# A change to a kernel

A Trainium2 kernel in Tile for eight cores. Each change is traced through the code before it is run; then its result is given, and at the end why.

## The inputs

From the reference program:

~~~python
D_MODEL = 2048
BATCH = 1
SEQ = 256
DEPTH = 1
HEAD_DIM = 64
MOBA_HEADS = 16
MOBA_BLOCK = 256
MOBA_TOPK = 3
MOBA_Q_CHUNK = 128
SWA_Q_HEADS = 16
SWA_KV_HEADS = 4
SWA_WINDOW = 128
SWA_BLOCK = 128
N_GROUPS = 4
EXPERTS_PER_GROUP = 8
N_EXPERTS = N_GROUPS * EXPERTS_PER_GROUP
EXPERT_TOP_K = 2
D_EXPERT = D_MODEL // 4
MOE_BLOCK = 128
RMS_EPS = 1e-6
MOBA_W = MOBA_HEADS * HEAD_DIM
SWA_Q_W = SWA_Q_HEADS * HEAD_DIM
SWA_KV_W = SWA_KV_HEADS * HEAD_DIM
IN_SIZES = [MOBA_W, MOBA_W, MOBA_W, SWA_Q_W, SWA_KV_W, SWA_KV_W, D_MODEL, D_MODEL]
IN_COLS = sum(IN_SIZES)
kernel_name = "hybrid_moba_swa_sink_hiermoe_block"
_drawn_inputs = setup_float32
def setup_float32(seed: int = 0) -> dict:
    key = jax.random.key(0)
    ks = jax.random.split(key, 20)
    L, D = DEPTH, D_MODEL
    f32 = jnp.float32
    nrm = lambda k, shape, fan_in: jax.random.normal(k, shape, f32) * fan_in ** -0.5
    gain = lambda k: 1.0 + 0.05 * jax.random.normal(k, (L, D), f32)
    return {
        "x": jax.random.normal(ks[0], (BATCH, SEQ, D), f32),
        "c": jax.random.normal(ks[1], (BATCH, D), f32),
        "w_ada": 0.5 * nrm(ks[2], (L, D, 6 * D), D),
        "b_ada": 0.02 * jax.random.normal(ks[3], (L, 6 * D), f32),
        "g_pre_mix": gain(ks[4]),
        "g_post_mix": gain(ks[5]),
        "w_in": nrm(ks[6], (L, D, IN_COLS), D),
        "swa_sinks": 0.5 * jax.random.normal(ks[7], (L, SWA_Q_HEADS), f32),
        "w_o_moba": nrm(ks[8], (L, MOBA_W, D), MOBA_W),
        "w_o_swa": nrm(ks[9], (L, SWA_Q_W, D), SWA_Q_W),
        "w_out": nrm(ks[10], (L, D, D), D),
        "g_pre_ffn": gain(ks[11]),
        "g_post_ffn": gain(ks[12]),
        "w_router_group": nrm(ks[13], (L, D, N_GROUPS), D),
        "b_router_group": 0.01 * jax.random.normal(ks[14], (L, N_GROUPS), f32),
        "w_router_expert": nrm(ks[15], (L, D, N_EXPERTS), D),
        "b_router_expert": 0.01 * jax.random.normal(ks[16], (L, N_EXPERTS), f32),
        "w_gate": nrm(ks[17], (L, N_EXPERTS, D, D_EXPERT), D),
        "w_up": nrm(ks[18], (L, N_EXPERTS, D, D_EXPERT), D),
        "w_down": nrm(ks[19], (L, N_EXPERTS, D_EXPERT, D), D_EXPERT),
    }
def setup_float32(seed=0):
    import zlib
    import numpy as np
    out = dict(_drawn_inputs(seed))
    spreads = {}
    factors = {'g_post_ffn': 4.168}
    for name, (base, spread) in spreads.items():
        noise = np.random.default_rng([zlib.crc32(name.encode()), seed]).standard_normal(out[name].shape)
        drawn = base * np.exp(spread * noise) if base else spread * noise
        out[name] = __import__('jax').numpy.asarray(drawn.astype(out[name].dtype))
    for name, factor in factors.items():
        out[name] = (out[name] * factor).astype(out[name].dtype)
    return out
def setup_inputs():
    return {k: jnp.asarray(v).astype(jnp.bfloat16) for k, v in setup_float32(0).items()}
~~~

## The kernel

This version passes the check below. Parts that the changes do not touch are left out, as marked.

~~~python
import ml_dtypes
import numpy as np
from concourse import mybir
import concourse.bass as bass
from concourse.libnrt import PhysicalAddress, get_dma_mask_from_physical, logical_to_physical_core_id
CORES = ("core_a", "core_b", "hbm")
G = [list(range(8))]
EPS = 1e-6
CAP = 64
NW = 14
DEPTH = 4
CHUNKS = ((0, 512), (512, 512), (1024, 512), (1536, 256), (1792, 256))
def input_shard_spec():
    return {
        "w_o_moba": (None, None, CORES),
        "w_o_swa": (None, None, CORES),
        "w_out": (None, CORES, None),
        "w_router_group": (None, CORES, None),
        "w_router_expert": (None, CORES, None),
        "w_gate": (None, CORES, None, None),
        "w_up": (None, CORES, None, None),
        "w_down": (None, CORES, None, None),
    }
def _tables():
    exp = np.zeros((8, 2, 128))
    for r in range(8):
        exp[r, r % 2, (r // 2) * 32:(r // 2) * 32 + 32] = 1
    c32 = exp.reshape(8, 256).astype(np.float32)
    heads = np.zeros((8, 8), np.float32)
    sl = 2.0 ** (-8.0 * np.arange(1, 17) / 16.0)
    for r in range(8):
        heads[r, :4] = sl[4 * (r % 4):4 * (r % 4) + 4]
        heads[r, 4:] = -1e30 if r < 4 else 0.0
    return c32, heads
def kernel(tc, ins, outs):
    nc = tc.nc
    f16, f32, bf = mybir.dt.float16, mybir.dt.float32, mybir.dt.bfloat16
    Act, Alu, AX = mybir.ActivationFunctionType, mybir.AluOpType, mybir.AxisListType
    V, S, PE, SP = nc.vector, nc.scalar, nc.tensor, nc.sync
    c32_np, heads_np = _tables()
    c32_d = nc.inline_tensor(c32_np, name="c32tab")
    heads_d = nc.inline_tensor(heads_np, name="headtab")
    with tc.sbuf_pool(name="w", bufs=NW) as wp, tc.sbuf_pool(name="a", bufs=1) as ap_, \
            tc.sbuf_pool(name="one", bufs=1) as one, tc.psum_pool(name="ps", bufs=1) as pp:
        oall = one.tile([128, 8, 512], f16, name="oall")
        d1 = one.tile([128, 2, 2048], f16, name="d1")
        H = one.tile([128, 2, 2048], f16, name="H")
        mod1 = one.tile([8, 2, 256], f32, name="mod1")
        mod2 = one.tile([8, 4, 256], f32, name="mod2")
        wrall = one.tile([128, 8, 72], bf, name="wrall")
        wmy = one.tile([128, 2, 4], f32, name="wmy")
        shared = [t[:] for t in (oall, d1, H, mod1, mod2, wrall, wmy)]
        with tc.collective(replica_groups=G, shared_outs=shared, sems=15) as cc, tc.manual_schedule():
            _body(tc, ins, outs, cc, wp, ap_, one, pp, oall, d1, H, mod1, mod2, wrall, wmy, c32_d, heads_d)
def _body(tc, ins, outs, cc, wp, ap_, one, pp, oall, d1, H, mod1, mod2, wrall, wmy, c32_d, heads_d):
    nc = tc.nc
    f16, f32, bf = mybir.dt.float16, mybir.dt.float32, mybir.dt.bfloat16
    Act, Alu, AX = mybir.ActivationFunctionType, mybir.AluOpType, mybir.AxisListType
    V, S, PE, SP, GP = nc.vector, nc.scalar, nc.tensor, nc.sync, nc.gpsimd
    early = tc.sbuf_pool(name="early", bufs=1)
    ep = early.__enter__()
    cur = [ep]
    def wt(shape, dt=bf):
        return wp.tile(shape, dt, tag="w", name="wtile")
    def at(shape, dt):
        return ap_.tile(shape, dt, tag="a", name="atile")
    BUFS = {"A": 4, "B": 2, "C": 1, "R": 1}
    def bank(tag, shape=(128, 512), dt=f32):
        return pp.tile(list(shape), dt, tag=tag, name="bank" + tag, bufs=BUFS[tag])
    sem_no = [0]
    held = []
    def bcast(out_ap, in_ap, pattern, kw="repeat", sizes=None, more=False):
        sem = cc.sems[sem_no[0]]
        held.append((out_ap, cc.remote_dma_broadcast_einops(out_ap, in_ap, remote_sem=sem, sizes=sizes, **{kw: pattern})))
        if more:
            return
        sem_no[0] += 1
        cc.wait_inc(sem, sum(i for _, i in held), acquire=[o for o, _ in held])
        held.clear()
    chain = []
    def wdma(out, in_, bound=True):
        i = SP.dma_start(out=out, in_=in_)
        if bound:
            if len(chain) >= DEPTH:
                tc.add_manual_dep(i.ins, chain[-DEPTH].ins.name, mybir.DependencyInfo(mybir.DependencyClass.Sync, mybir.DependencyReason.DATA), reason="bound the weight DMAs in flight")
            chain.append(i)
    crow = one.tile([16, 128], bf, name="crow")
# ... lines 88 to 92 left out
    expand_t = one.tile([8, 256], f32, name="expand")
    expand = expand_t[:].rearrange("p (h m) -> p h m", h=2)
# ... lines 95 to 97 left out
    wada = []
    def load_ada(c, bound=True):
        t = wt([128, 16, 256])
        for hf in range(4):
            wdma(t[:, 4 * hf:4 * hf + 4, :], ins["w_ada"][0, hf * 512:hf * 512 + 512, bass.ds(psp * 256 + c * 2048, 256)].rearrange("(t p) f -> p t f", p=128), bound)
        wada.append(t)
    bada = ep.tile([1, 2, 256], bf, name="bada")
    bada2 = ep.tile([8, 128], bf, name="bada2")
    grow = one.tile([8, 4, 256], bf, name="grow")
    wrs = one.tile([128, 2, 36], bf, name="wrs")
    rb = one.tile([32, 36], bf, name="rb")
    heads = one.tile([128, 8], f32, name="heads")
    sinkb = one.tile([128, 4], bf, name="sinkb")
    ksel = ep.tile([128, 4, 128], f16, name="ksel")
    xmy = one.tile([128, 512], bf, name="xmy")
    def load_grow(i, n):
        SP.dma_start(out=grow[:, i, :], in_=ins[n][0].rearrange("(r f) -> r f", r=8))
# ... lines 115 to 131 left out
    def load_in(off):
        t = wt([128, 16, 256])
        for hf in range(4):
            wdma(t[:, 4 * hf:4 * hf + 4, :], ins["w_in"][0, hf * 512:hf * 512 + 512, bass.ds(off, 256)].rearrange("(t p) f -> p t f", p=128))
            if smalls:
                smalls.pop(0)()
        return t
# ... lines 139 to 142 left out
    mhalf = one.tile([128, 1], f32, name="mhalf")
    GP.memset(mhalf[:], -0.5)
    eps = one.tile([128, 1], f32, name="eps")
    GP.memset(eps[:], EPS)
    warm = one.tile([128, 1], f32, name="warm")
    S.activation(warm[:], mhalf[:], Act.Tanh)
    ones16 = one.tile([128, 128], f16, name="ones16")
    GP.memset(ones16[:], 1.0)
    ident = one.tile([128, 128], f16, name="ident")
    ident16 = ident[:]
    GP.affine_select(out=ident16, in_=ones16[:], pattern=[[-1, 128]], compare_op=Alu.is_equal, fill=0.0, base=0, channel_multiplier=1)
    dist = ep.tile([128, 384], f32, name="dist")
    far = ep.tile([128, 128], f32, name="far")
    upper_t = one.tile([128, 128], f16, name="upper")
    upper = upper_t[:]
    iota_t = one.tile([128, CAP], f16, name="iota")
    iota = iota_t[:]
    extra = one.tile([128, 2, 2048], f16, name="extra")
    def more_tables():
        GP.iota(dist[:, 0:128], [[1, 128]], base=0, channel_multiplier=-1, allow_small_or_imprecise_dtypes=True)
        GP.iota(dist[:, 128:384], [[1, 256]], base=-128, channel_multiplier=-1, allow_small_or_imprecise_dtypes=True)
        for c0 in (0, 256):
            GP.affine_select(out=dist[:, c0:c0 + 128], in_=dist[:, c0:c0 + 128], pattern=[[-1, 128]], compare_op=Alu.is_ge, fill=-1e30, base=0, channel_multiplier=1)
        GP.affine_select(out=far[:], in_=ones16[:], pattern=[[-1, 128]], compare_op=Alu.is_ge, fill=0.0, base=0, channel_multiplier=1)
        GP.affine_select(out=upper, in_=ones16[:], pattern=[[1, 128]], compare_op=Alu.is_gt, fill=0.0, base=0, channel_multiplier=-1)
        GP.iota(iota, [[1, CAP]], base=1, channel_multiplier=0, allow_small_or_imprecise_dtypes=True)
    def rstd_of(ss, rows, name, between=None):
        r = cur[0].tile([rows, 1], f32, name=name, bufs=2)
        V.tensor_scalar(out=r[:], in0=ss, scalar1=1.0 / 2048.0, scalar2=EPS, op0=Alu.mult, op1=Alu.add)
        r2 = cur[0].tile([rows, 1], f32, name=name + "p", bufs=2)
        GP.tensor_tensor(out=r2[:], in0=r[:], in1=mhalf[0:rows, :], op=Alu.pow)
        if between:
            between()
        return r2
    ctan = ep.tile([16, 128], f32, name="ctan")
    S.activation(ctan[:], crow[:], Act.Tanh, scale=0.5)
    csil = ep.tile([16, 128], f16, name="csil")
    V.scalar_tensor_tensor(out=csil[:], in0=ctan[:], scalar=1.0, in1=crow[:], op0=Alu.add, op1=Alu.mult)
    ctp = bank("B", (128, 16), f16)
    PE.transpose(ctp[:], csil[:], ident16[0:16, 0:16])
    condT = ep.tile([128, 16], f16, name="condT")
    V.tensor_scalar(out=condT[:], in0=ctp[:], scalar1=0.5, scalar2=None, op0=Alu.mult)
# ... lines 185 to 187 left out
    row1 = ep.tile([1, 2, 256], f32, name="row1")
    def mod_row(c):
        ps = bank("R", (1, 256))
        PE.matmul(ps[:], ones16[0:1, 0:1], bada[:, c, :], start=True, stop=False)
        for t in range(16):
            PE.matmul(ps[:], condT[:, t:t + 1], wada[c][:, t, :], start=False, stop=(t == 15))
        return ps
    for j in range(2):
        ss = ep.tile([128, 1], f32, name="ssx", bufs=2)
        S.activation(xn[:, j, :], x[:, j, :], Act.Square, accum_out=ss[:])
        r = rstd_of(ss[:], 128, "rsx")
        V.tensor_scalar(out=xn[:, j, :], in0=x[:, j, :], scalar1=r[:], scalar2=None, op0=Alu.mult)
    def xtrans(j):
        for g in range(2):
            tp = bank("B", (128, 8, 128), f16)
            for i in range(8):
                t = 8 * g + i
                PE.transpose(tp[:, i, :], xn[:, j, t * 128:(t + 1) * 128], ident16)
            (S.copy if g else V.tensor_copy)(xnT[:, 8 * g:8 * g + 8, j * 128:(j + 1) * 128], tp[:])
    ident32 = one.tile([128, 128], f32, name="ident32")
# ... lines 208 to 213 left out
    mine = ep.tile([128, 32], f16, name="mine")
# ... lines 215 to 218 left out
    for q in range(4):
        PE.matmul(xps[q * 32:q * 32 + 32, :], mine[:], xhalf[:, q * 512:q * 512 + 512], start=True, stop=True, tile_position=(0, q * 32))
    S.copy(xmy[:], xps[:])
    rps = mod_row(1)
    V.tensor_copy(row1[:, 1, :], rps[:])
    bcast(mod1[:].rearrange("r c f -> r (c f)"), row1[:].rearrange("o c f -> o (c f)"), "R p f -> S (R p) f")
    sel = one.tile([128, 2, 32], f16, name="sel")
    GP.memset(sel[:], 0.0)
    bm = one.tile([128, 128], f32, name="bm")
    with nc.allow_low_precision("sums of one 1 and zeros"):
        for j in range(2):
            V.reduce_sum(out=sel[:, j, 16 * j:16 * j + 16], in_=ident16.rearrange("p (k a) -> p a k", a=16), axis=AX.X)
    V.reduce_sum(out=bm[:, 0:32], in_=ident16.rearrange("p (k a) -> p a k", a=32), axis=AX.X)
    for k in range(1, 4):
        GP.tensor_copy(bm[:, 32 * k:32 * k + 32], bm[:, 0:32])
    pick = ep.tile([128, 256], f16, name="pick")
    GP.memset(pick[:], 0.0)
    GP.tensor_copy(pick[:, 0:128], ident16)
    for c in range(2):
        g64 = (pve & 3) * 64 if c == 0 else 128 + (pve & 1) * 64 - (pve & 2) * 64
        for d in range(2):
            for hf in range(2):
                off = ((hi_ve * 255) & g64) + (1 - hi_ve) * (64 * hf if c == d else 128)
                V.tensor_copy(ksel[:, 2 * c + d, 64 * hf:64 * hf + 64], pick[:, bass.ds(off.with_bounds(max_val=192), 64)])
    arow = ep.tile([8, 256], f32, name="arow")
    V.scalar_tensor_tensor(out=arow[:], in0=mod1[:, 1, :], scalar=1.0, in1=grow[:, 0, :], op0=Alu.add, op1=Alu.mult)
    mtp = bank("B", (128, 4, 8))
    for b in range(2):
        PE.transpose(mtp[:, 2 + b, :], mod1[:, 0, b * 128:(b + 1) * 128], ident32[0:8, 0:8])
    for b in range(2):
        PE.transpose(mtp[:, b, :], arow[:, b * 128:(b + 1) * 128], ident32[0:8, 0:8])
    mcol = ep.tile([128, 4, 8], f32, name="mcol")
    V.tensor_copy(mcol[:], mtp[:])
    for t in range(16):
        R, b = t // 2, t % 2
        if t % 4 == 1:
            S.activation(hT[:, t, :], xnT[:, t, :], Act.Identity, scale=mcol[:, b, R:R + 1], bias=mcol[:, 2 + b, R:R + 1])
        else:
            (GP if t in (3, 7, 11) else V).tensor_scalar(out=hT[:, t, :], in0=xnT[:, t, :], scalar1=mcol[:, b, R:R + 1], scalar2=mcol[:, 2 + b, R:R + 1], op0=Alu.mult, op1=Alu.add)
    GP.memset(extra[:], 0.0)
    wga = load_in(psp * 256 + 4608)
    wgb = load_in(psp * 256 + 6656)
    wo = wt([128, 16, 256])
    for i, n in enumerate(("w_o_moba", "w_o_swa")):
        for hf in range(2):
            wdma(wo[:, 8 * i + 4 * hf:8 * i + 4 * hf + 4, :], ins[n][0, hf * 512:hf * 512 + 512, :].rearrange("(t p) f -> p t f", p=128))
    wout = wt([128, 2, 2048])
    for q in range(2):
        for hf in range(2):
            wdma(wout[:, hf, q * 1024:q * 1024 + 1024], ins["w_out"][0, hf * 128:hf * 128 + 128, q * 1024:q * 1024 + 1024])
    for c in range(2, 6):
        load_ada(c)
    wg, wu, wd = {}, {}, {}
    def load_half(name, e, h):
        t = wt([128, 8, 512])
        for hf in range(4):
            r0 = h * 1024 + hf * 256
            wdma(t[:, 2 * hf:2 * hf + 2, :], ins[name][0, e, r0:r0 + 256, :].rearrange("(t p) f -> p t f", p=128))
        return t
    for pr in range(2):
        es = (2 * pr, 2 * pr + 1)
        for e in es:
            wg[e] = [load_half("w_gate", e, 0), load_half("w_gate", e, 1)]
            wu[e] = [load_half("w_up", e, 0), load_half("w_up", e, 1)]
        for h in range(2):
            for e in es:
                wd.setdefault(e, []).append(wt([128, 4, 1024]))
            for c0, n in CHUNKS if pr else [(c, 512) for c in range(0, 2048, 512)]:
                if c0 // 1024 != h:
                    continue
                lo = c0 % 1024
                for e in es:
                    for k, m in ((0, 2), (2, 1), (3, 1)) if (e, c0) == (3, CHUNKS[-1][0]) else ((0, 2), (2, 2)):
                        wdma(wd[e][h][:, k:k + m, lo:lo + n], ins["w_down"][0, e, k * 128:(k + m) * 128, c0:c0 + n].rearrange("(t p) f -> p t f", p=128), pr == 0)
    QT = ep.tile([128, 2, 256], f16, name="QT")
    KT = ep.tile([128, 2, 256], f16, name="KT")
    VV = ep.tile([128, 2, 256], f16, name="VV")
    kf = ep.tile([128, 2, 256], f16, name="kf")
    kps = [bank("A", (128, 256)) for _ in range(2)]
    for t in range(16):
        for b in range(2):
            PE.matmul(kps[b][:], wk[:, t, b * 128:(b + 1) * 128], hT[:, t, :], start=(t == 0), stop=(t == 15))
    S.copy(kf[:, 0, :], kps[0][:])
    V.tensor_copy(kf[:, 1, :], kps[1][:])
    pen = ep.tile([128, 1], f32, name="pen")
    V.tensor_scalar(out=pen[:], in0=heads[:, 4:5], scalar1=-1.0, scalar2=-1e30, op0=Alu.mult, op1=Alu.add)
    V.scalar_tensor_tensor(out=dist[:, 128:256], in0=far[:], scalar=pen[:], in1=dist[:, 128:256], op0=Alu.mult, op1=Alu.add)
    sink8 = ep.tile([128, 4], f32, name="sink8")
    V.tensor_tensor(out=sink8[:], in0=sinkb[:], in1=heads[:, 4:8], op=Alu.add)
    for b in range(2):
        qps = bank("A", (128, 256))
        for t in range(16):
            PE.matmul(qps[:], wq[:, t, b * 128:(b + 1) * 128], hT[:, t, :], start=(t == 0), stop=(t == 15))
        V.tensor_scalar(out=QT[:, b, :], in0=qps[:], scalar1=0.125, scalar2=None, op0=Alu.mult)
        if b == 0:
            kp2 = bank("C", (128, 2, 256))
            for d in range(2):
                for c in range(2):
                    PE.matmul(kp2[:, d, :], ksel[:, 2 * c + d, :], kf[:, c, :], start=(c == 0), stop=(c == 1))
            S.copy(KT[:], kp2[:])
    oT = ep.tile([128, 2, 256], f16, name="oT")
    sc, P, PT = [], [], []
    V_ps = bank("C", (128, 2, 256))
    for h in range(4):
        b, o = h // 2, 64 * (h % 2)
        t = bank("A", (128, 384))
        PE.matmul(t[:, 0:128], QT[o:o + 64, b, 0:128], KT[o:o + 64, b, 0:128], start=True, stop=True)
        PE.matmul(t[:, 128:384], QT[o:o + 64, b, 128:256], KT[o:o + 64, b, 0:256], start=True, stop=True)
        sc.append(t)
    for j in range(2):
# ... lines 329 to 331 left out
    def soft_a(h):
        s = ep.tile([128, 512], f32, name="s2", bufs=4)
        V.scalar_tensor_tensor(out=s[:, 0:384], in0=dist[:], scalar=heads[:, h:h + 1], in1=sc[h][:], op0=Alu.mult, op1=Alu.add)
        mx = ep.tile([128, 2], f32, name="mx", bufs=4)
        V.reduce_max(out=mx[:, 0:1], in_=s[:, 0:128], axis=AX.X)
        V.reduce_max(out=mx[:, 1:2], in_=s[:, 128:384], axis=AX.X)
        n = ep.tile([128, 2], f32, name="nm", bufs=4)
        V.tensor_scalar(out=n[:], in0=mx[:], scalar1=sink8[:, h:h + 1], scalar2=-1.0, op0=Alu.max, op1=Alu.mult)
        p = ep.tile([128, 384], f16, name="P", bufs=4)
        m = ep.tile([128, 2], f32, name="sm", bufs=4)
        S.activation(p[:, 0:128], s[:, 0:128], Act.Exp, bias=n[:, 0:1], accum_out=m[:, 0:1])
        S.activation(p[:, 128:384], s[:, 128:384], Act.Exp, bias=n[:, 1:2], accum_out=m[:, 1:2])
        es = ep.tile([128, 2], f32, name="es", bufs=4)
        S.activation(es[:], n[:], Act.Exp, bias=sink8[:, h:h + 1])
        P.append(p)
        st.append((m, es))
    def soft_b(h):
        m, es = st[h]
        p = P[h]
        r = ep.tile([128, 2], f32, name="rs", bufs=4)
        V.tensor_tensor(out=m[:], in0=m[:], in1=es[:], op=Alu.add)
        V.reciprocal(out=r[:], in_=m[:])
        V.tensor_scalar(out=p[:, 0:128], in0=p[:, 0:128], scalar1=r[:, 0:1], scalar2=None, op0=Alu.mult)
        V.tensor_scalar(out=p[:, 128:384], in0=p[:, 128:384], scalar1=r[:, 1:2], scalar2=None, op0=Alu.mult)
    def ptrans(h):
        tp = bank("B", (128, 384), f16)
        for i in range(3):
            PE.transpose(tp[:, i * 128:(i + 1) * 128], P[h][:, i * 128:(i + 1) * 128], ident16)
        t = ep.tile([128, 384], f16, name="PT", bufs=4)
        S.copy(t[:], tp[:])
        PT.append(t)
    def pv(b):
        ops = bank("A", (128, 256))
        for h in (2 * b, 2 * b + 1):
            o = 64 * (h % 2)
            PE.matmul(ops[o:o + 64, :], VV[:, 0, h * 64:h * 64 + 64], PT[h][:, 0:256], start=True, stop=False)
            PE.matmul(ops[o:o + 64, 128:256], VV[:, 1, h * 64:h * 64 + 64], PT[h][:, 256:384], start=False, stop=True)
        V.tensor_copy(oT[:, b, :], ops[:])
        bcast(oall[:, :, b * 256:b * 256 + 256], oT[:, b, :], "R p f -> S p R f")
    sg = ep.tile([128, 2, 512], f32, name="sg")
    def gate_mm(ps, w, b):
        for t in range(16):
            PE.matmul(ps[:, b, :], w[:, t, b * 128:(b + 1) * 128], hT[:, t, :], start=(t == 0), stop=(t == 15))
# ... lines 375 to 401 left out
    def mod_col(c):
        for b in range(2):
            k = 2 * (c - 2) + b
            for t in range(16):
                PE.matmul(mps[:, k:k + 1], wada[c][:, t, b * 128:(b + 1) * 128], condT[:, t:t + 1], start=(t == 0), stop=(t == 15))
# ... lines 407 to 413 left out
    yT = ep.tile([128, 2, 2, 128], f16, name="yT")
    for c in range(2):
        yA = ep.tile([128, 512], f32, name="s2", bufs=4)
        yB = ep.tile([128, 512], f32, name="s2", bufs=4)
        V.scalar_tensor_tensor(out=yA[:, 0:256], in0=sg[:, 0, c * 256:c * 256 + 256], scalar=1.0, in1=yAB[0][c][:], op0=Alu.add, op1=Alu.mult)
        V.scalar_tensor_tensor(out=yB[:, 0:256], in0=sg[:, 1, c * 256:c * 256 + 256], scalar=1.0, in1=yAB[1][c][:], op0=Alu.add, op1=Alu.mult)
        tok = lambda t: t[:, 0:256].rearrange("p (s j a) -> p s j a", j=2, a=16)
        V.tensor_tensor(out=yT[:, c].rearrange("p j (s a) -> p s j a", a=16), in0=tok(yA), in1=tok(yB), op=Alu.add)
    for c in range(3, 6):
        mod_col(c)
    mcs = ep.tile([128, 8], f32, name="mcs")
# ... lines 425 to 427 left out
    row2 = ep.tile([8, 128], f32, name="row2")
    V.tensor_tensor(out=row2[:], in0=rtp[:], in1=bada2[:], op=Alu.add)
    bcast(mod2[:].rearrange("r c f -> r (c f)"), row2[:], "R p f -> S R (p f)", more=True)
    bcast(wrall[:], wrs[:].rearrange("p t e -> p (t e)"), "R p f -> S p R f")
    def sum_block(ps, d, c0, n):
        q, lo = c0 // 512, c0 % 512
        for j in range(2):
            PE.matmul(ps[q * 32:q * 32 + 32, lo:lo + n], sel[:, j, :], d[:, j, c0:c0 + n], start=(j == 0), stop=(j == 1), tile_position=(0, q * 32))
# ... lines 436 to 449 left out
    lp = late.__enter__()
    cur[0] = lp
    wr32 = lp.tile([128, 16, 36], f32, name="wr32")
    GP.tensor_copy(wr32[:], wrall[:].rearrange("p r (t e) -> p (r t) e", t=2))
    gv = mod2
    V.tensor_tensor(out=gv[:, 0, :], in0=mod2[:, 0, :], in1=grow[:, 1, :], op=Alu.mult)
    V.scalar_tensor_tensor(out=gv[:, 2, :], in0=mod2[:, 2, :], scalar=1.0, in1=grow[:, 2, :], op0=Alu.add, op1=Alu.mult)
    V.tensor_tensor(out=gv[:, 3, :], in0=mod2[:, 3, :], in1=grow[:, 3, :], op=Alu.mult)
    GB = lp.tile([128, 4, 512], f32, name="GB")
    def gb_rows(i, ex=expand):
        ps = bank("R")
        for hh in range(2):
            PE.matmul(ps[:, hh * 256:hh * 256 + 256], ex[0:8, hh, :], gv[:, i, :], start=True, stop=True)
        S.copy(GB[:, i, :], ps[:])
    h2f = lp.tile([128, 512], f16, name="h2f")
    def row_rstd(src, name, between, split=False):
        ss = lp.tile([128, 2], f32, name=name + "s")
        parts = 2 if split else 1
        S.activation(h2f[:, 0:512 // parts], src[:, 0:512 // parts], Act.Square, accum_out=ss[:, 0:1])
        if split:
            V.scalar_tensor_tensor(out=h2f[:, 256:512], in0=src[:, 256:512], scalar=1.0, in1=src[:, 256:512], op0=Alu.mult, op1=Alu.mult, accum_out=ss[:, 1:2])
        ps = bank("B", (128, 1))
        for k in range(parts):
            PE.matmul(ps[:], bm[:], ss[:, k:k + 1], start=(k == 0), stop=(k == parts - 1))
        return rstd_of(ps[:], 128, name, between)
    gb_rows(0)
    gb_rows(2)
    y1 = bank("C")
    for q in range(4):
        sum_block(y1, d1, q * 512, 512)
    x2 = one.tile([128, 512], f32, name="x2")
    h2 = lp.tile([128, 512], f32, name="h2")
    r1 = row_rstd(y1, "r1", lambda: V.tensor_tensor(out=h2[:], in0=y1[:], in1=GB[:, 0, :], op=Alu.mult))
    V.scalar_tensor_tensor(out=x2[:], in0=h2[:], scalar=r1[:], in1=xmy[:], op0=Alu.mult, op1=Alu.add)
    gb_rows(1)
    r2 = row_rstd(x2, "r2", lambda: V.tensor_tensor(out=h2[:], in0=x2[:], in1=GB[:, 2, :], op=Alu.mult), True)
    V.scalar_tensor_tensor(out=h2[:], in0=h2[:], scalar=r2[:], in1=GB[:, 1, :], op0=Alu.mult, op1=Alu.add)
    S.copy(h2f[:], h2[:])
    sem, tot = cc.sems[sem_no[0]], 0
    sem_no[0] += 1
    for q in range(4):
        tot += cc.remote_dma_broadcast_einops(H[:, :, q * 512:q * 512 + 512], h2f[q * 32:q * 32 + 32, :], remote_sem=sem, repeat="R (j p) f -> S (R p) j f", sizes={"j": 2})
    cc.wait_inc(sem, tot, acquire=[H[:]])
    tp = bank("B", (128, 4, 128))
    for b in range(4):
        PE.transpose(tp[:, b, :], h2[:, b // 2 * 256 + b % 2:b // 2 * 256 + 256:2], ident32[:])
    h2T = lp.tile([128, 4, 128], f32, name="h2T")
    V.tensor_copy(h2T[:], tp[:])
# ... lines 498 to 501 left out
    L = lp.tile([32, 36], f32, name="L")
    V.tensor_tensor(out=L[:], in0=lps[:], in1=rb[:], op=Alu.add)
    gmx = lp.tile([32, 2], f32, name="gmx")
    V.reduce_max(out=gmx[:, 0:1], in_=L[:, 0:4], axis=AX.X)
    V.tensor_scalar(out=gmx[:, 1:2], in0=gmx[:, 0:1], scalar1=-1.0, scalar2=None, op0=Alu.mult)
    eg = lp.tile([32, 4], f32, name="eg")
    gs = lp.tile([32, 1], f32, name="gs")
    S.activation(eg[:], L[:, 0:4], Act.Exp, bias=gmx[:, 1:2], accum_out=gs[:])
    pen = lp.tile([32, 4], f32, name="pen")
    V.tensor_scalar(out=pen[:], in0=L[:, 0:4], scalar1=gmx[:, 0:1], scalar2=1e30, op0=Alu.is_ge, op1=Alu.mult)
    V.tensor_scalar(out=pen[:], in0=pen[:], scalar1=-1e30, scalar2=None, op0=Alu.add)
    eL = lp.tile([32, 4, 8], f32, name="eL")
    V.tensor_tensor(out=eL[:], in0=L[:, 4:36].rearrange("p (g e) -> p g e", g=4), in1=pen[:].unsqueeze(2).broadcast_to([32, 4, 8]), op=Alu.add)
    eLf = eL[:].rearrange("p g e -> p (g e)")
    t8 = lp.tile([32, 8], f32, name="t8")
    V.max(out=t8[:], in_=eLf)
    nt1 = lp.tile([32, 1], f32, name="nt1")
    V.tensor_scalar(out=nt1[:], in0=t8[:, 0:1], scalar1=-1.0, scalar2=None, op0=Alu.mult)
    ex = lp.tile([32, 32], f32, name="ex")
    S.activation(ex[:], eLf, Act.Exp, bias=nt1[:])
    wt_ = lp.tile([32, 32], f32, name="wt_")
    den = lp.tile([32, 1], f32, name="den")
    V.scalar_tensor_tensor(out=wt_[:], in0=eLf, scalar=t8[:, 1:2], in1=ex[:], op0=Alu.is_ge, op1=Alu.mult, accum_out=den[:])
    V.tensor_tensor(out=den[:], in0=den[:], in1=gs[:], op=Alu.mult)
    fac = lp.tile([32, 1], f32, name="fac")
    V.reciprocal(out=fac[:], in_=den[:])
    V.tensor_scalar(out=wt_[:], in0=wt_[:], scalar1=fac[:], scalar2=None, op0=Alu.mult)
    bcast(wmy[:], wt_[:], "R (j p) (S e) -> S (R p) j e", kw="rearrange", sizes={"j": 2, "e": 4})
    exq = lp.tile([8, 2, 128], f32, name="exq")
    perm = lp.tile([128, 128], f32, name="perm")
    GP.tensor_copy(perm[:].rearrange("p (t q) -> p t q", q=4), ident32[:].rearrange("p (q t) -> p t q", q=4))
    for hh in range(2):
        GP.tensor_copy(exq[:, hh, :].rearrange("p (t q) -> p t q", q=4), expand[0:8, hh, :].rearrange("p (q t) -> p t q", q=4))
    gb_rows(3, exq)
    ps = bank("C")
    PE.matmul(ps[:], perm[:], x2[:], start=True, stop=True)
    S.copy(x2[:], ps[:])
    selq = lp.tile([128, 4, 2, 128], f16, name="selq")
    GP.memset(selq[:], 0.0)
    for q in range(4):
        GP.tensor_copy(selq[:, q, :, q:128:4], sel[:])
    bmq = lp.tile([128, 128], f32, name="bmq")
    V.reduce_sum(out=bmq[:, 0:128:4], in_=ident16.rearrange("p (t a) -> p t a", a=4), axis=AX.X)
    for a in range(1, 4):
        GP.tensor_copy(bmq[:, a:128:4], bmq[:, 0:128:4])
    M = lp.tile([128, 2, 4], f16, name="M")
    V.tensor_scalar(out=M[:], in0=wmy[:], scalar1=0.0, scalar2=None, op0=Alu.is_gt)
    pos = bank("B", (128, 3, 4))
    PE.matmul(pos[:, 0, :], upper, M[:, 0, :], start=True, stop=True)
    PE.matmul(pos[:, 1, :], ones16[:], M[:, 0, :], start=True, stop=False)
    PE.matmul(pos[:, 1, :], upper, M[:, 1, :], start=False, stop=True)
    for j in range(2):
        PE.matmul(pos[:, 2, :], ones16[:], M[:, j, :], start=(j == 0), stop=(j == 1))
    pm = lp.tile([128, 8], f32, name="pm")
    V.scalar_tensor_tensor(out=pm[:], in0=pos[:, 0:2, :].rearrange("p j e -> p (j e)"), scalar=1.0, in1=M[:].rearrange("p j e -> p (j e)"), op0=Alu.add, op1=Alu.mult)
    OH = lp.tile([128, 2, 4 * CAP], f16, name="OH")
    OHv = OH[:].rearrange("p j (e s) -> p (j e) s", s=CAP)
    V.tensor_tensor(out=OHv, in0=iota.unsqueeze(1).broadcast_to([128, 8, CAP]), in1=pm[:].unsqueeze(2).broadcast_to([128, 8, CAP]), op=Alu.is_equal)
    most = lp.tile([1, 4], f32, name="most")
    V.reduce_max(out=most[:, 0:1], in_=pos[0:1, 2, :], axis=AX.X)
    V.tensor_scalar(out=most[:, 1:2], in0=most[:, 0:1], scalar1=float(CAP), scalar2=None, op0=Alu.is_gt)
    V.tensor_scalar(out=most[:, 2:3], in0=most[:, 0:1], scalar1=float(2 * CAP), scalar2=most[:, 1:2], op0=Alu.is_gt, op1=Alu.add)
    V.tensor_scalar(out=most[:, 3:4], in0=most[:, 0:1], scalar1=float(3 * CAP), scalar2=most[:, 2:3], op0=Alu.is_gt, op1=Alu.add)
    rounds = lp.tile([1, 1], mybir.dt.int32, name="rounds")
    V.tensor_copy(rounds[:], most[:, 3:4])
    XG = at([128, 16, 4 * CAP], f16)
    for g in range(8):
        ps = bank("A", (128, 2, 4 * CAP))
# ... lines 570 to 573 left out
        if g % 2:
            S.copy(XG[:, 2 * g:2 * g + 2, :], ps[:])
        else:
            V.tensor_copy(XG[:, 2 * g:2 * g + 2, :], ps[:])
    OHW = lp.tile([128, 2, 4 * CAP], f16, name="OHW")
    V.scalar_tensor_tensor(out=OHW[:].rearrange("p j (e s) -> p (j e) s", s=CAP), in0=OHv, scalar=0.5, in1=wmy[:].rearrange("p j e -> p (j e)").unsqueeze(2).broadcast_to([128, 8, CAP]), op0=Alu.mult, op1=Alu.mult)
    tp = bank("B", (128, 4, 128), f16)
    for pr in range(2):
        for j in range(2):
            PE.transpose(tp[:, 2 * pr + j, :], OHW[:, j, pr * 128:(pr + 1) * 128], ident16)
    SC = lp.tile([128, 4, 128], f16, name="SC")
    V.tensor_copy(SC[:], tp[:])
    ET = mybir.EngineType
    regs = {}
    for eng, e in ((ET.PE, PE), (ET.Activation, S), (ET.DVE, V), (ET.Pool, GP)):
        regs[eng] = nc.values_load(rounds[0:1, 0:1], engines=[eng], min_val=0, max_val=3, skip_runtime_bounds_check_because="a sum of three comparisons lies in 0..3")
    xo = lp.tile([128, 4, CAP], f16, name="xo")
    xg = lp.tile([128, 16, CAP], f16, name="xg")
    xz = lp.tile([CAP, 512], f16, name="xz")
    xs = lp.tile([CAP, 2, 128], f16, name="xs")
    xp = lp.tile([128, 2], f32, name="xp")
    xsil = lp.tile([128, 4, CAP], f32, name="xsil")
    xact = lp.tile([128, 4, CAP], f16, name="xact")
    wbuf = oall[:].bitcast(bf)
    def overflow(rnd, e):
        V.tensor_scalar(out=xp[:], in0=pmv[:, :, e], scalar1=float(-CAP * rnd), scalar2=None, op0=Alu.add)
        for j in range(2):
            V.tensor_scalar(out=xo[:, j, :], in0=iota, scalar1=xp[:, j:j + 1], scalar2=None, op0=Alu.is_equal)
            V.tensor_scalar(out=xo[:, 2 + j, :], in0=xo[:, j, :], scalar1=wmy[:, j, e:e + 1], scalar2=0.5, op0=Alu.mult, op1=Alu.mult)
        tpx = bank("B", (CAP, 2, 128), f16)
        for j in range(2):
            PE.transpose(tpx[:, j, :], xo[:, 2 + j, :], ident16)
        V.tensor_copy(xs[:], tpx[:])
        for g in range(2):
# ... lines 608 to 613 left out
        for name in ("w_gate", "w_up"):
            acc = bank("A", (128, 4, CAP))
            GP.dma_start(out=wbuf, in_=ins[name][0, e, 0:1024, :].rearrange("(t p) f -> p t f", p=128))
            part = bank("A", (128, 4, CAP))
            for h, ps in ((0, acc), (1, part)):
                if h:
                    GP.dma_start(out=wbuf, in_=ins[name][0, e, 1024:2048, :].rearrange("(t p) f -> p t f", p=128))
                for c in range(4):
                    for t in range(8):
                        PE.matmul(ps[:, c, :], wbuf[:, t, c * 128:(c + 1) * 128], xg[:, 8 * h + t, :], start=(t == 0), stop=(t == 7))
            dst = xsum[len(gx)]
            V.tensor_copy(dst[:], acc[:])
            V.tensor_tensor(out=dst[:], in0=dst[:], in1=part[:], op=Alu.add)
            gx.append(dst)
        S.activation(xsil[:], gx[0][:], Act.Tanh, scale=0.5)
        V.scalar_tensor_tensor(out=xsil[:], in0=xsil[:], scalar=1.0, in1=gx[0][:], op0=Alu.add, op1=Alu.mult)
        V.tensor_tensor(out=xact[:], in0=xsil[:], in1=gx[1][:], op=Alu.mult)
        for q in range(4):
            GP.dma_start(out=wbuf[:, 0:4, :], in_=ins["w_down"][0, e, :, q * 512:q * 512 + 512].rearrange("(t p) f -> p t f", p=128))
            zz = bank("A", (CAP, 512))
            for k in range(4):
                PE.matmul(zz[:], xact[:, k, :], wbuf[:, k, :], start=(k == 0), stop=(k == 3))
            V.tensor_copy(xz[:], zz[:])
            for j in range(2):
                ps = bank("A")
                PE.matmul(ps[:], xs[:, j, :], xz[:], start=True, stop=True)
                V.tensor_tensor(out=extra[:, j, q * 512:q * 512 + 512], in0=extra[:, j, q * 512:q * 512 + 512], in1=ps[:], op=Alu.add)
    xsum = [lp.tile([128, 4, CAP], f32, name="xsum%d" % i) for i in range(2)]
    pmv = pm[:].rearrange("p (j e) -> p j e", e=4)
    def gu_tiles():
        return (bank("B", (128, 8, CAP)), lp.tile([128, 4, CAP], f32, name="sil", bufs=2), lp.tile([128, 4, CAP], f16, name="act", bufs=2))
    def gate_up(e, gu, sil, act):
        for w, m0 in ((wg[e], 0), (wu[e], 4)):
            for t in range(16):
                for c in range(4):
                    PE.matmul(gu[:, m0 + c, :], w[t // 8][:, t % 8, c * 128:(c + 1) * 128], XG[:, t, e * CAP:(e + 1) * CAP], start=(t == 0 and c == 0), stop=(t == 15 and c == 3))
        S.activation(sil[:], gu[:, 0:4, :], Act.Tanh, scale=0.5)
        V.scalar_tensor_tensor(out=sil[:], in0=sil[:], scalar=1.0, in1=gu[:, 0:4, :], op0=Alu.add, op1=Alu.mult)
        V.tensor_tensor(out=act[:], in0=sil[:], in1=gu[:, 4:8, :], op=Alu.mult)
        return act
    lead = [(bank(tag, (128, 8, CAP)),) + gu_tiles()[1:] for tag in ("C", "R")]
    for gu, sil, act in lead:
        PE.matmul(gu[:, 0, 0:1], ones16[:], M[:, 0, 0:1], start=True, stop=True)
        V.memset(sil[:, 0, 0:1], 0.0)
        V.memset(act[:, 0, 0:1], 0.0)
    for arm in tc.Switch(regs, 4):
        for rnd in range(1, arm + 1):
            for e in range(4):
                overflow(rnd, e)
        for e in range(2):
            gate_up(e, *lead[e])
    ss3 = lp.tile([128, 2], f32, name="ss3")
    GP.memset(ss3[:], 0.0)
    Z = oall[:].rearrange("p r f -> p (r f)").rearrange("p (j f) -> p j f", j=2)
    yp2 = H
    def down(z, e, act, c0, n, ks):
        i = e % 2
        for k in ks:
            PE.matmul(z[64 * i:64 * i + 64, 0:n], act[:, k, :], wd[e][c0 // 1024][:, k, c0 % 1024:c0 % 1024 + n], start=(k == 0), stop=(k == 3))
    def combine0(c):
        cs = slice(512 * c, 512 * c + 512)
        for j in range(2):
            ps = bank("A")
            PE.matmul(ps[:], SC[:, j, :], Z[:, 0, cs], start=True, stop=True)
            V.tensor_tensor(out=extra[:, j, cs], in0=ps[:], in1=extra[:, j, cs], op=Alu.add)
    for c in range(4):
        z = bank("B")
        for ks in ((0, 1), (2, 3)):
            for e in range(2):
                down(z, e, lead[e][2], 512 * c, 512, ks)
        (V.tensor_copy if c % 2 else S.copy)(Z[:, 0, 512 * c:512 * c + 512], z[:])
        if c > 0:
            combine0(c - 1)
    combine0(3)
    acts = {e: gate_up(e, *gu_tiles()) for e in (2, 3)}
    S.activation(warm[:], eps[:], Act.Sqrt)
    sums, zs = {}, {}
    def pieces(ci, *which):
        c0, n = CHUNKS[ci]
        if ci not in zs:
            zs[ci] = bank("B")
        for e, ks in which:
            down(zs[ci], e, acts[e], c0, n, ks)
    def keep(ci):
        c0, n = CHUNKS[ci]
        (V.tensor_copy if ci == 1 else S.copy)(Z[:, 1, c0:c0 + n], zs[ci][:, 0:n])
    def begin(ci):
        c0, n = CHUNKS[ci]
        sums[ci, 1] = bank("A")
        PE.matmul(sums[ci, 1][:, 0:n], ident16, extra[:, 1, c0:c0 + n], start=True, stop=False)
    def gather(ci, j):
        c0, n = CHUNKS[ci]
        fresh = (ci, j) not in sums
        if fresh:
            sums[ci, j] = bank("A")
        PE.matmul(sums[ci, j][:, 0:n], SC[:, 2 + j, :], Z[:, 1, c0:c0 + n], start=fresh, stop=True)
    def settle(ci, j):
        c0, n = CHUNKS[ci]
        if j == 1 and ci in (1, 2, 4):
            S.copy(yp2[:, 1, c0:c0 + n], sums[ci, 1][:, 0:n])
        else:
            V.tensor_tensor(out=yp2[:, j, c0:c0 + n], in0=sums[ci, j][:, 0:n], in1=extra[:, j, c0:c0 + n], op=Alu.add)
    def send(*cis):
        b0, b1 = CHUNKS[cis[0]][0], sum(CHUNKS[cis[-1]])
        bcast(d1[:, :, b0:b1], yp2[:, :, b0:b1], "R (S a) j f -> S (R a) j f", kw="rearrange")
    lo2, hi2 = (0, 1), (2, 3)
    four = ((2, lo2), (3, lo2), (2, hi2), (3, hi2))
    pieces(0, *four)
    keep(0)
    pieces(1, *four)
    keep(1)
    for j in range(2):
        gather(0, j)
        settle(0, j)
    begin(1)
    gather(1, 1)
    settle(1, 1)
    pieces(2, *four)
    keep(2)
# ... lines 733 to 737 left out
    keep(3)
    for ci in (2, 3):
        for j in range(2):
            gather(ci, j)
            settle(ci, j)
        send(ci)
    pieces(4, *four)
    keep(4)
    begin(4)
    for j in range(2):
        gather(4, j)
        settle(4, j)
    send(4)
    fo = h2
    GP.memset(yp2[:, 0, 0:2048:256], 0.0)
    lo, hi = slice(0, 256), slice(256, 512)
    ylo, yhi = bank("C", (128, 256)), bank("R", (128, 256))
    def total(y, c0, first=False, last=False):
        q = c0 // 512
        for j in range(2):
            PE.matmul(y[:], selq[:, q, j, :], d1[:, j, c0:c0 + 256], start=first and j == 0, stop=last and j == 1)
    def squares(y, cs, k):
        S.activation(h2f[:, cs], y[:], Act.Square, accum_out=ss3[:, k:k + 1])
    def scaled(y, cs):
        V.tensor_tensor(out=fo[:, cs], in0=y[:], in1=GB[:, 3, cs], op=Alu.mult)
    for q in range(4):
        total(ylo, 512 * q, q == 0, q == 3)
        if q < 3:
            total(yhi, 512 * q + 256, q == 0)
    squares(ylo, lo, 0)
    scaled(ylo, lo)
    total(yhi, 1792, last=True)
    squares(yhi, hi, 1)
    ps = bank("B", (128, 1))
    for k in range(2):
        PE.matmul(ps[:], bmq[:], ss3[:, k:k + 1], start=(k == 0), stop=(k == 1))
    r3 = lp.tile([128, 1], f32, name="r3")
    S.activation(r3[:], ps[:], Act.Sqrt, scale=1.0 / 2048.0, bias=eps[:])
    scaled(yhi, hi)
    V.reciprocal(out=r3[:], in_=r3[:])
    fb = lp.tile([128, 512], bf, name="fb")
    for cs in (lo, hi):
        V.scalar_tensor_tensor(out=fb[:, cs], in0=fo[:, cs], scalar=r3[:], in1=x2[:, cs], op0=Alu.mult, op1=Alu.add)
    quads = [(slice(64 * a, 64 * a + 64), cs) for cs in (lo, hi) for a in range(2)]
    fin = [cc.sems[sem_no[0] + q] for q in range(4)]
    for arm in tc.SwitchCoreId([mybir.EngineType.Pool], n=512):
        rank = arm.logical % 8
        base = arm.logical - rank
        phys = [logical_to_physical_core_id(base + k, arm.node_id_4, trn_type="TRN2") for k in range(8)]
        to = PhysicalAddress.from_phys(phys[0])
        masks = [get_dma_mask_from_physical(p, phys[0]) for p in phys]
        for q, (rows, cs) in enumerate(quads):
            cc.remote_dma(oall[rows, rank, cs].bitcast(bf), fb[rows, cs], remote_sem=fin[q], pid=to.pnc, routing_id=to.rid, dma_engine_mask=masks[rank])
        if rank == 0:
            for q, (rows, cs) in enumerate(quads):
                cc.wait_inc(fin[q], sum(m.bit_count() for m in masks), acquire=[oall[rows, :, cs]])
    ov = outs[0][0].rearrange("(r t) (q f) -> (t q) r f", t=32, q=4)
    for arm in tc.Switch({ET.SP: 7 - psp}, 8):
        if arm == 7:
            for rows, cs in quads:
                SP.dma_start(out=ov[rows, :, cs], in_=oall[rows, :, cs].bitcast(bf))
    late.__exit__(None, None, None)
~~~

## The check

Each version is built for the chip and then run in the instruction-level simulator with its race detector on. The run must end, and the outputs must be finite and agree with the reference within bounds. A version can fail by a data race, a semaphore race, a deadlock, NaN or inf, wrong values, a read of memory that it has not written, or a refusal by the build. The simulator fills memory that was never written with NaN and refuses most reads of bytes that still belong to an earlier tile. Tile gives a tile its slot at its first write; tiles of one tag take their slots in the order in which the code first writes them, while other ready work may be reordered; a deadlock over slots is found when the kernel is built. The race detector takes semaphore waits and drains, with what follows from them, as order. Queue order serves between TensorE's matmuls and transposes, except in the row-tile case below; on another engine it does not order a compute instruction's write after an earlier compute instruction's read, whatever the distance. It also counts as data races, when nothing orders them, two engines on one PSUM bank and 32-partition quadrant, reads included; two matmuls from different row tiles of one tiling mode into one bank and quadrant; and two Pool instructions in which different Q7 cores both read or both write the same 16 partitions, the cores being counted from each operand's start partition. A wait on an engine's compute instruction covers its earlier compute instructions. Most reads of SBUF or PSUM bytes last written under another tensor's name are refused, padding included.

## Change 1, to the kernel above

~~~diff
--- before.py
+++ after.py
@@ -527,23 +527,6 @@
     V.reciprocal(out=fac[:], in_=den[:])
     V.tensor_scalar(out=wt_[:], in0=wt_[:], scalar1=fac[:], scalar2=None, op0=Alu.mult)
     bcast(wmy[:], wt_[:], "R (j p) (S e) -> S (R p) j e", kw="rearrange", sizes={"j": 2, "e": 4})
-    exq = lp.tile([8, 2, 128], f32, name="exq")
-    perm = lp.tile([128, 128], f32, name="perm")
-    GP.tensor_copy(perm[:].rearrange("p (t q) -> p t q", q=4), ident32[:].rearrange("p (q t) -> p t q", q=4))
-    for hh in range(2):
-        GP.tensor_copy(exq[:, hh, :].rearrange("p (t q) -> p t q", q=4), expand[0:8, hh, :].rearrange("p (q t) -> p t q", q=4))
-    gb_rows(3, exq)
-    ps = bank("C")
-    PE.matmul(ps[:], perm[:], x2[:], start=True, stop=True)
-    S.copy(x2[:], ps[:])
-    selq = lp.tile([128, 4, 2, 128], f16, name="selq")
-    GP.memset(selq[:], 0.0)
-    for q in range(4):
-        GP.tensor_copy(selq[:, q, :, q:128:4], sel[:])
-    bmq = lp.tile([128, 128], f32, name="bmq")
-    V.reduce_sum(out=bmq[:, 0:128:4], in_=ident16.rearrange("p (t a) -> p t a", a=4), axis=AX.X)
-    for a in range(1, 4):
-        GP.tensor_copy(bmq[:, a:128:4], bmq[:, 0:128:4])
     M = lp.tile([128, 2, 4], f16, name="M")
     V.tensor_scalar(out=M[:], in0=wmy[:], scalar1=0.0, scalar2=None, op0=Alu.is_gt)
     pos = bank("B", (128, 3, 4))
@@ -664,6 +647,19 @@
             gate_up(e, *lead[e])
     ss3 = lp.tile([128, 2], f32, name="ss3")
     GP.memset(ss3[:], 0.0)
+    exq = lp.tile([8, 2, 128], f32, name="exq")
+    perm = lp.tile([128, 128], f32, name="perm")
+    GP.tensor_copy(perm[:].rearrange("p (t q) -> p t q", q=4), ident32[:].rearrange("p (q t) -> p t q", q=4))
+    for hh in range(2):
+        GP.tensor_copy(exq[:, hh, :].rearrange("p (t q) -> p t q", q=4), expand[0:8, hh, :].rearrange("p (q t) -> p t q", q=4))
+    selq = lp.tile([128, 4, 2, 128], f16, name="selq")
+    GP.memset(selq[:], 0.0)
+    for q in range(4):
+        GP.tensor_copy(selq[:, q, :, q:128:4], sel[:])
+    bmq = lp.tile([128, 128], f32, name="bmq")
+    V.reduce_sum(out=bmq[:, 0:128:4], in_=ident16.rearrange("p (t a) -> p t a", a=4), axis=AX.X)
+    for a in range(1, 4):
+        GP.tensor_copy(bmq[:, a:128:4], bmq[:, 0:128:4])
     Z = oall[:].rearrange("p r f -> p (r f)").rearrange("p (j f) -> p j f", j=2)
     yp2 = H
     def down(z, e, act, c0, n, ks):
@@ -687,6 +683,10 @@
     combine0(3)
     acts = {e: gate_up(e, *gu_tiles()) for e in (2, 3)}
     S.activation(warm[:], eps[:], Act.Sqrt)
+    gb_rows(3, exq)
+    ps = bank("C")
+    PE.matmul(ps[:], perm[:], x2[:], start=True, stop=True)
+    S.copy(x2[:], ps[:])
     sums, zs = {}, {}
     def pieces(ci, *which):
         c0, n = CHUNKS[ci]
@@ -756,24 +756,22 @@
         q = c0 // 512
         for j in range(2):
             PE.matmul(y[:], selq[:, q, j, :], d1[:, j, c0:c0 + 256], start=first and j == 0, stop=last and j == 1)
-    def squares(y, cs, k):
-        S.activation(h2f[:, cs], y[:], Act.Square, accum_out=ss3[:, k:k + 1])
-    def scaled(y, cs):
-        V.tensor_tensor(out=fo[:, cs], in0=y[:], in1=GB[:, 3, cs], op=Alu.mult)
+    def scaled(eng, y, cs):
+        eng.tensor_tensor(out=fo[:, cs], in0=y[:], in1=GB[:, 3, cs], op=Alu.mult)
     for q in range(4):
         total(ylo, 512 * q, q == 0, q == 3)
         if q < 3:
             total(yhi, 512 * q + 256, q == 0)
-    squares(ylo, lo, 0)
-    scaled(ylo, lo)
+    V.scalar_tensor_tensor(out=h2f[:, lo], in0=ylo[:], scalar=1.0, in1=ylo[:], op0=Alu.mult, op1=Alu.mult, accum_out=ss3[:, 0:1])
     total(yhi, 1792, last=True)
-    squares(yhi, hi, 1)
+    S.activation(h2f[:, hi], yhi[:], Act.Square, accum_out=ss3[:, 1:2])
     ps = bank("B", (128, 1))
-    for k in range(2):
-        PE.matmul(ps[:], bmq[:], ss3[:, k:k + 1], start=(k == 0), stop=(k == 1))
+    for k in (1, 0):
+        PE.matmul(ps[:], bmq[:], ss3[:, k:k + 1], start=(k == 1), stop=(k == 0))
     r3 = lp.tile([128, 1], f32, name="r3")
     S.activation(r3[:], ps[:], Act.Sqrt, scale=1.0 / 2048.0, bias=eps[:])
-    scaled(yhi, hi)
+    scaled(V, ylo, lo)
+    scaled(V, yhi, hi)
     V.reciprocal(out=r3[:], in_=r3[:])
     fb = lp.tile([128, 512], bf, name="fb")
     for cs in (lo, hi):
~~~

### Trace

1. The hunks in order.
   - (a) Removed after `bcast(wmy...)`: exq, perm, gb_rows(3) (bank R), the perm matmul (bank C), `S.copy(x2...)`, selq and bmq.
   - (b) Added after the Switch and `GP.memset(ss3...)`: exq, perm, selq and bmq, with the same shapes and names, in pool lp.
   - (c) Added after `S.activation(warm[:], eps[:], Act.Sqrt)`: `gb_rows(3, exq)` on tag R, the perm matmul on tag C, and the copy into x2.
   - (d) The tail. `squares` is gone. The lo half is squared on V from bank C, and the hi half on S from bank R. The bmq matmul runs k in (1, 0). `scaled` takes an engine, and both calls come after the Sqrt.

2. Hunks (a) and (b): are the moved tables written before their first reads? exq is written by two GP copies at partitions 0 to 7 and first read by `gb_rows(3, exq)`, which now comes later. perm is written by one GP copy and first read by the perm matmul in (c). selq is zeroed, then columns q, q+4, ... are copied for q = 0, 1, 3; its first read is `total(ylo, 0, ...)` in the tail. bmq gets columns 0, 4, ..., 124 from V, then a = 1, 2, 3 from GP, so all 128 columns are filled before `PE.matmul(ps[:], bmq[:]...)`. Nothing printed between the old and new places reads any of the four, apart from the moved lines themselves. Their sources (ident32, expand, sel, ident16) are in pool one and are not rewritten in the printed lines.

3. Do the moved Pool instructions pair different Q7 cores on the same partitions? Each operand (perm, ident32, exq, expand, selq, sel, bmq) starts at partition 0, so the core for a given partition is the same in all of them. The neighbour `GP.memset(ss3[:], 0.0)` also starts at partition 0. The V write of bmq before the GP copies is a cross-engine dependency on one tile, for which Tile emits semaphores. No Pool pairing conflict arises.

4. Hunk (c), tags R and C, each with one slot. On the printed lines the old order was R: gb_rows(0), (2), (1), (3), lead[1], yhi; and C: y1, the perm bank, lead[0], ylo. Now R runs gb_rows(1), lead[1], gb_rows(3), yhi, and C runs y1, lead[0], perm bank, ylo. lead[0] and lead[1] are first written by the one-column matmuls `PE.matmul(gu[:, 0, 0:1]...)` and last read inside `gate_up(e, *lead[e])` in the Switch. The new gb_rows(3) is after that Switch, so its PE write waits on V's last read `V.tensor_tensor(out=act[:], in0=sil[:], in1=gu[:, 4:8, :]...)` from both leads. The acts for experts 2 and 3 use `gu_tiles()`, tag B. No later read of a lead's gu appears, because `down` reads `lead[e][2]`, which is SBUF. The slots pass in code order and no cycle forms.

5. Who reads x2 between its old and new permutation? x2 is unpermuted until (c). Its printed readers are row_rstd(x2), which precedes the routing, the perm matmul, and the final `fb` line, which follows (c). The final line still sees the permuted rows. `S.copy(x2[:], ps[:])` overwrites x2 after the matmul that reads it; the copy needs ps from that matmul, so its wait orders the overwrite as well. GB row 3 is written by S.copy in gb_rows(3) and read by `scaled`, which is later. gv is mod2, whose row 3 is set well before and which no printed line rewrites.

6. The table on ScalarE: (c) puts S.copy after the Sqrt warm-up. The Trainium skill's "ScalarE: Activation LUTs" page says copy is filler in every set, so there is no wrong-table question from these copies; Square is used after this warm-up in either version.

7. Hunk (d), the bmq matmul: for k = 1, `start=(k == 1)` is True and stop False; for k = 0, start is False and `stop=(k == 0)` True. The first issued clears the bits and the second accumulates. The order is right. ss3 column 0 comes from V and column 1 from S, over the GP memset, on distinct bytes; PE reads each with a dependency on its writer.

8. Hunk (d), bank sharing: ylo is in C and yhi is in R. While V squares ylo, PE writes yhi with `total(yhi, 1792, last=True)`, in another bank. Then S reads yhi, while V holds ylo only. `scaled(V, yhi, hi)` follows S's Square read of the same bank; Tile serialises two engines on one bank. h2f halves 0:256 and 256:512 are disjoint. `fo` is h2, whose earlier readers (transposes, the h2f copy) are long past.

9. Hunk (d), the new V operand:

   `V.scalar_tensor_tensor(out=h2f[:, lo], in0=ylo[:], scalar=1.0, in1=ylo[:], op0=Alu.mult, op1=Alu.mult, accum_out=ss3[:, 0:1])`

   ylo is `bank("C", (128, 256))`, from pool pp, which is PSUM. So in0 and in1 are both tensor inputs from PSUM. Does that hold for VectorE? The Trainium skill's "PSUM — Partial Sum Buffer" page says a VectorE instruction may take at most one tensor input from PSUM; given two, the second reads as zeros and no error is reported. The listed exceptions are pointer scalars and the MATCH_VALUE_LOAD pairs; this instruction is neither. That both inputs name the same bytes is not an exception. The similar split line in row_rstd takes `src` = x2, which is SBUF, and y1 (PSUM) goes there with split False to ScalarE Square, which has one input. The gate lines pair `sil` (SBUF) with gu (PSUM). So this is the only printed place with two PSUM tensors.

10. Following it with numbers: the product is (ylo * 1.0) * 0 = 0 in all 256 columns, so ss3[:, 0] = 0. ps then holds only the hi half's squares, roughly half of the row sum. r3 = 1 / sqrt(half mean + eps), about 1.41 times too large. The final line `fb = fo * r3 + x2` scales the whole FFN branch by about 1.41, and g_post_ffn carries the factor 4.168, so the branch is large beside x2. Everything stays finite: the hi half is non-zero and eps is added. Whether the builder instead refuses two PSUM inputs is not shown in the printed lines; the skill's words are that no error is reported.

11. Remaining places: `scaled(V, ...)` has y in PSUM and GB in SBUF, one PSUM input each, so it is legal. The left-out overflow lines are partly unseen; the change does not touch them.

12. Weighing: the moves of tables, banks and x2 close on steps 2 to 5. The single fault is step 9, which is certain on every schedule. Its effect is finite and wrong values through r3; a refusal of the operand pair at build is the second possibility, and a simulator that does not model the rule the third. The forecast is wrong values.

Verdict before the run: it gives wrong values (chance of passing: 19 in 100).

### Result

The version was refused by the build.

~~~text
AssertionError: scalar_tensor_tensor: in0 and in1 cannot both be in PSUM; an instruction reads at most one non-scalar input from PSUM (copy one to SBUF first)
~~~

## Trying a fix

Step 9 found this fault. The message's scalar_tensor_tensor is the new lo-half square, whose in0 and in1 are both ylo, a tile of bank C in PSUM. Only the refusal replaces the forecast wrong values. One input has to come from SBUF; fo[:, lo] is free until scaled(V, ylo, lo) writes it.

~~~diff
--- before.py
+++ after.py
@@ -763,5 +763,6 @@
         if q < 3:
             total(yhi, 512 * q + 256, q == 0)
-    V.scalar_tensor_tensor(out=h2f[:, lo], in0=ylo[:], scalar=1.0, in1=ylo[:], op0=Alu.mult, op1=Alu.mult, accum_out=ss3[:, 0:1])
+    V.tensor_copy(fo[:, lo], ylo[:])
+    V.scalar_tensor_tensor(out=h2f[:, lo], in0=fo[:, lo], scalar=1.0, in1=ylo[:], op0=Alu.mult, op1=Alu.mult, accum_out=ss3[:, 0:1])
     total(yhi, 1792, last=True)
     S.activation(h2f[:, hi], yhi[:], Act.Square, accum_out=ss3[:, 1:2])
~~~

The square now reads fp32 fo from SBUF and ylo from PSUM, so the product and its sum are those of ylo and the operand rule holds. No tile or bank is added. New is a write of fo by scaled after the square reads it, which Tile orders as a dependency on one tile. The build stopped at this line, so a fault in the moved R and C banks or later lines could still show; the trace's reading of them makes that unlikely. Chance of passing: 88 in 100.

The patched version passed the check.

The run confirms that, with `ylo` copied to `fo[:, lo]` first, the square builds and the moved tables, banks and x2 copy pass together; no run tested those hunks alone, and the patched version was not run on a chip. The patch cures the fault and keeps the square on VectorE, at the price of one more VectorE instruction over 256 columns. Squaring `ylo` by a one-input ScalarE `Act.Square` is another mend.

## Why change 1 failed

The deciding rule is the builder's: an instruction reads at most one non-scalar input from PSUM, whether or not both operands name one tile. The Trainium skill's "PSUM — Partial Sum Buffer" page states the same limit for VectorE. Before the change, `squares` kept these lines legal through ScalarE's `Act.Square`, which takes one tensor input.

On a chip. The build refuses this version, so no program exists and nothing reaches a chip.

The trace in hindsight. Step 9 found the line and the rule. Step 10 then went wrong: it let the instruction run with a second operand of zeros, giving "ss3[:, 0] = 0" and an r3 about 1.41 times too large, and step 12 ranked "a refusal of the operand pair at build" second. Both rested on the page's statement that no error is reported, which describes the chip. Step 10 granted that a refusal was not shown in the printed lines, but the ranking let the statement about the chip speak for the builder as well.

The evidence before the run was the line itself, where both operands are visibly the PSUM tile `ylo`, together with the check's own list, which counts a refusal by the build among the failures. An operand rule that shows from the pools alone is one a builder can test before anything executes. No printed line shows the assertion, so a refusal was the likelier outcome rather than a certain one.

Step 2 has a slip: it says that `selq` is filled "for q = 0, 1, 3", but the loop is `for q in range(4)`, so q = 2 is copied too and `total` finds all four filled. Step 4 is loose where it makes the write of `gb_rows(3)` wait "from both leads": its slot, tag R, was held by `lead[1]` alone, and the perm matmul on tag C takes the slot of `lead[0]`. A wait on VectorE's last read of `lead[1]` does cover its earlier read of `lead[0]`. Step 4's lists of the printed order also leave out earlier users: the bank of `mod_row` on R, and `kp2` and `V_ps` on C. The change moves none of these. None of this changes the outcome. The pass of the patched version, which keeps the moves, agrees with the closings of steps 2 to 5 for the check.

To carry over. When a change adds a VectorE instruction with two tensor inputs, or changes one of its inputs, check the pool of each. Moving a square from ScalarE is one such case. Two non-scalar PSUM inputs, even the same tile twice, are refused by this builder; pointer scalars and the inputs of the MATCH_VALUE_LOAD pairs do not count, so otherwise forecast the refusal before working out wrong values.
